# A change to a kernel

A Trainium2 kernel in raw Bass. Each change is traced through the code before it is run; then its result is given, and at the end why.

## The inputs

From the reference program:

~~~python
D_MODEL = 1024
BATCH = 1
SEQ = 512
DEPTH = 2
HEAD_DIM = 64
ROPE_THETA = 10000.0
EPS = 1e-6
NEG_INF = -1e30
Q_BLOCK = 128
MLA_HEADS = 4
MLA_Q_RANK = 256
MLA_KV_RANK = 128
MLA_NOPE = 64
MLA_ROPE = 32
MLA_V = 64
SWA_HEADS = 4
SWA_KV_HEADS = 2
SWA_WINDOW = 128
DIFF_HEADS = 4
DIFF_QK = 32
DIFF_V = 2 * DIFF_QK
HY_CH = 256
HY_ORDER = 2
HY_DIRS = 2
HY_SHORT = 3
HY_EMB = 33
HY_BANDS = (HY_EMB - 1) // 2
HY_FFN = 64
HY_TARGET = 1e-2
HY_MIN_DECAY = math.log(HY_TARGET) / 1.5
HY_MAX_DECAY = math.log(HY_TARGET) / 0.3
MLA_COLS = MLA_Q_RANK + MLA_KV_RANK + MLA_ROPE
SWA_COLS = (SWA_HEADS + 2 * SWA_KV_HEADS) * HEAD_DIM
DIFF_COLS = DIFF_HEADS * (4 * DIFF_QK + DIFF_V)
HY_COLS = (HY_ORDER + 1) * HY_CH
IN_COLS = MLA_COLS + SWA_COLS + DIFF_COLS + HY_COLS
D_MIX = MLA_HEADS * MLA_V + SWA_HEADS * HEAD_DIM + DIFF_HEADS * DIFF_V + HY_CH
N_GROUPS = 4
EXPERTS_PER_GROUP = 8
N_EXPERTS = N_GROUPS * EXPERTS_PER_GROUP
TOP_K = 2
D_EXPERT = 256
MOE_BLOCK = 128
~~~

The reference program's inputs, by name, type and shape:

~~~text
x: float32 [1, 512, 1024]
c: float32 [1, 1024]
positions: int32 [1, 512]
ln1_g: float32 [2, 1024]
ln2_g: float32 [2, 1024]
ada_w: float32 [2, 1024, 6144]
ada_b: float32 [2, 6144]
w_in: float32 [2, 1024, 2464]
mla_q_norm: float32 [2, 256]
mla_kv_norm: float32 [2, 128]
mla_w_uq: float32 [2, 256, 384]
mla_w_ukv: float32 [2, 128, 512]
swa_sink: float32 [2, 4]
diff_lambda: float32 [2, 4, 32]
diff_norm_g: float32 [2, 64]
hy_conv_w: float32 [2, 3, 768]
hy_conv_b: float32 [2, 768]
hy_w1: float32 [2, 33, 64]
hy_b1: float32 [2, 64]
hy_w2: float32 [2, 64, 64]
hy_b2: float32 [2, 64]
hy_w3: float32 [2, 64, 64]
hy_b3: float32 [2, 64]
hy_w4: float32 [2, 64, 1024]
hy_sin_freq: float32 [2, 3, 64]
hy_bias: float32 [2, 2, 256]
w_out: float32 [2, 1024, 1024]
router_g_w: float32 [2, 1024, 4]
router_g_b: float32 [2, 4]
router_e_w: float32 [2, 1024, 32]
router_e_b: float32 [2, 32]
moe_w_gate: float32 [2, 32, 1024, 256]
moe_w_up: float32 [2, 32, 1024, 256]
moe_w_down: float32 [2, 32, 256, 1024]
final_g: float32 [1024]
~~~

## The kernel

This version passes the check below. Parts that the changes do not touch are left out, as marked.

~~~python
from contextlib import ExitStack
import math
import numpy as np
import concourse.bass as bass
from concourse import mybir
F32 = mybir.dt.float32
I32 = mybir.dt.int32
ALU = mybir.AluOpType
ACT = mybir.ActivationFunctionType
X = mybir.AxisListType.X
P = 128
DEPTH, D, S = 2, 1024, 512
NT = S // P
KT = D // P
EPS = 1e-6
NEG = -1e30
# ... lines 17 to 25 left out
ADA = 768
N_ADA = 6 * D // ADA
NE, NG, EPG, F = 32, 4, 8, 256
TURN = [EPG * (i % NG) + i // NG for i in range(NE)]
CAP = 64
READ_AT = 24
EXTRA = 2 * S // CAP - 1
EMPTY = 4096.0
def host_constants():
# ... lines 35 to 54 left out
    tri = (q[:, None] < q[None, :]) * 1.0
# ... lines 56 to 60 left out
    out = {"k_dft": dft, "k_z": z[order].T, "k_window": window,
           "k_mask": mask, "k_inv": np.concatenate(inv)[None], "k_lam": np.array(lam), "k_tri": tri,
           "k_ident": np.eye(P), "k_misc": misc[None], "k_blocks": np.stack([block_id, block_at]), "k_empty": np.full((P, 2 * S * NE // P), EMPTY)}
    return {n: np.ascontiguousarray(a, dtype=np.float32) for n, a in out.items()}
def trunk(nc, a, out):
# ... lines 66 to 71 stand in the diff
    with ctx:
        def sb(name, shape, dt=F32):
            return ctx.enter_context(nc.sbuf_tensor(name, shape, dt))
        def sem(name):
            return ctx.enter_context(nc.semaphore(name))
# ... lines 77 to 79 left out
        x_tok = sb("x_tok", [P, NT, D])
        mod = sb("mod", [P, 4, D])
# ... lines 82 to 84 left out
        pr_r = sb("pr_r", [P, 3072])
        c_rep = sb("c_rep", [P, KT, 32])
        part = sb("part", [P, ADA])
        rope_t = sb("rope_t", [P, NT, 96])
        ident = sb("ident", [P, P])
# ... lines 90 to 96 stand in the diff
        def at(buf, off, *dims, rows=P):
            n = int(np.prod(dims))
            v = buf[0:rows, off:off + n]
            if len(dims) == 1:
                return v
            names = "abcd"[:len(dims)]
            return v.rearrange(f"p ({' '.join(names)}) -> p {' '.join(names)}", **{names[i]: dims[i] for i in range(len(dims))})
        small_at = [0]
# ... lines 105 to 111 stand in the diff
        def ar(off, *dims, rows=P):
            return at(big, ARENA + off, *dims, rows=rows)
# ... lines 114 to 134 left out
        hT = at(ht_r, 0, KT, S)
# ... lines 136 to 140 left out
        sh1, gsc1, ln1 = mod[:, 1, :], mod[:, 2, :], at(ydT.rearrange("p c s -> p (c s)"), 0, D)
# ... lines 142 to 145 left out
        h_tok = at(pr_r, 0, 2, D)
# ... lines 147 to 153 left out
        prob, probT = at(ht_r, 2 * S, PB, S), at(pr_r, 0, TB, S)
        ln2 = ar(12288, D)
        h2_tok = ar(12288 + D, NT, D)
        xg, yg = at(ht_r, 0, 4, S), at(ht_r, 2048, 4, S)
# ... lines 158 to 163 stand in the diff
            o = rt[0]
            rt[0] += int(np.prod(dims))
            assert rt[0] <= 3072, rt
            return at(mix_r, o, *dims, rows=rows)
        parts_room = rb(S)
        lg = rb(NT, 36)
        row_tab = at(pr_r, 1024, 2, NT, 3, NE)
        id_of, chosen, w_of = (row_tab[:, :, :, j] for j in range(3))
        m1, m2 = chosen[:, 0], chosen[:, 1]
        msum = rb(NT, NE)
        cum = rb(NT, NE)
# ... lines 175 to 186 stand in the diff
        block_id, block_at = rb(NE * 7), rb(NE * 7)
        o_idx, o_row = rb(2), rb(1)
        r_w = rb(KT, 36)
        r_b = rb(36)
        dest_i = sb("dest_i", [P, 2, NT], I32)
        slot_i = sb("slot_i", [P, NE], I32)
# ... lines 193 to 199 left out
        nss, nrs, f_s = sm(NT), sm(NT), sm(4)
        css, crs = sm(2 * NT), sm(2 * NT)
        lv = sm(P)
        mx, nm, rs = lv[:, 0:64], lv[:, 64:P], sm(64)
        c_sb, pos_f = lv[:, 0:KT], rs[:, 0:NT]
# ... lines 205 to 212 stand in the diff
        pos_i = sb("pos_i", [P, NT], I32)
        iota_c, iota_e = misc[:, 0:CAP], misc[:, 0:NE]
        desc8 = misc[:, CAP:CAP + EPG]
        bank = [ctx.enter_context(nc.psum_tensor(f"bank{i}", [P, 512], F32)) for i in range(8)]
        first_load, c_in, z_in, bias_in = (sem(n) for n in "first_load c_in z_in bias_in".split())
        sq_used, mods_in, job_done, job_taken_v, job_taken_a, sq_free = (
            sem(n) for n in "sq_used mods_in job_done job_taken_v job_taken_a sq_free".split())
        ada_stored, parts_in = sem("ada_stored"), sem("parts_in")
        fin_sq, fin_mid, fin_rs, fin_row = (sem(n) for n in "fin_sq fin_mid fin_rs fin_row".split())
        out_row = [sem(f"out_row{i}") for i in range(2)]
        table_dma = sem("table_dma")
        gathered = [sem(f"gathered{i}") for i in range(4)]
        scattered = [sem(f"scattered{i}") for i in range(4)]
        over_gathered, over_scattered = sem("over_gathered"), sem("over_scattered")
        ready_v, ready_a = sem("ready_v"), sem("ready_a")
        taken_v, taken_a = sem("taken_v"), sem("taken_a")
        v_step, a_step, g_step = sem("v_step"), sem("a_step"), sem("g_step")
        slot_full = [sem(f"slot_full{i}") for i in range(6)]
        hy_in, net_in, vec_in = (sem(n) for n in "hy_in net_in vec_in".split())
        x_in = [sem(f"x_in{t}") for t in range(NT)]
        dft_in, mod_in, ln2_in, mla_w_in, fill_in, rw_in, hot_ready, ov_i = (
            sem(n) for n in "dft_in mod_in ln2_in mla_w_in fill_in rw_in hot_ready ov_i".split())
# ... lines 235 to 240 stand in the diff
        css_ready, crs_ready, cn_ready = sem("css_ready"), sem("crs_ready"), sem("cn_ready")
        kpe_ready, ktok_ready, qr_ready, ropeb_ready, ropec_ready, padded = (
            sem(n) for n in "kpe_ready ktok_ready qr_ready ropeb_ready ropec_ready padded".split())
        nm_ready, swa_s, prob_b, diff_ready, lam_pre, lam_exp = (
# ... lines 245 to 252 stand in the diff
            sem("ov_" + n) for n in "w i2 x xt gu sil act at aT y yv t".split())
        x_stored, gate_ready, pairw_ready = (sem(n) for n in "x_stored gate_ready pairw_ready".split())
        waited = sem("waited")
        ones_set, ang_ready, rope_ready, tables_ready = (sem(n) for n in ("ones_set", "ang_ready", "rope_ready", "tables_ready"))
        c_ready, rep_ready, sines_ready, iota_ready, final_in = (
            sem(n) for n in "c_ready rep_ready sines_ready iota_ready final_in".split())
# ... lines 259 to 272 left out
            def bank(self, name):
                if self.n >= 4:
                    self.pe.wait_ge(self.taken, self.n - 3)
                number[in_layer[0], name] = (self.group, self.n)
                self.n += 1
                return bank[self.first + (self.n - 1) % 4]
# ... lines 279 to 281 left out
            def take(self, name):
                assert of(name)[1] == self.n, (name, of(name), self.n)
                self.n += 1
                self.eng.wait_ge(self.ready, self.n)
                return bank[self.first + (self.n - 1) % 4]
        def done(eng, name):
            g, n = of(name)
            eng.wait_ge(ready_v if g == "v" else ready_a, n + 1)
        def taken(eng, name):
            g, n = of(name)
            eng.wait_ge(taken_v if g == "v" else taken_a, n + 1)
# ... lines 293 to 354 left out
        EXPERT_SLOTS = [list(SIX) + [SIX[i % 4] for i in range(NE - 6)], [SIX[i % 6] for i in range(NE)]]
# ... lines 356 to 364 left out
        def before_in_slot(e):
            slots = EXPERT_SLOTS[in_layer[0]]
# ... lines 367 to 374 left out
        def chunk_used(eng, c):
            kind, which = c
# ... lines 377 to 406 left out
        def _(pe):
            def mm(o, l, r, start=True, stop=True):
                return nc.tensor.matmul(o, l, r, start=start, stop=stop)
            V = Products(pe, "v", 0, taken_v)
            A = Products(pe, "a", 4, taken_a)
            def layer(l):
# ... lines 413 to 475 left out
                else:
                    pe.wait_ge(parts_in, 16 * 3)
                    for c in range(3):
                        for half, (lo, n) in enumerate(((0, 512), (512, 256))):
                            mm(V.bank(f"m{c}{half}")[:, 0:n], ones[0:4, :], next_parts[c][:, lo:lo + n]).then_inc(ready_v, 1)
# ... lines 481 to 483 left out
                def filter_dft(name, w, m, rhs, kt0):
# ... lines 485 to 487 left out
                    last.then_inc(ready_v, 1)
# ... lines 489 to 491 left out
                def filter_sin(m):
                    filter_dft(f"fde{m}", sin_e, m, fdif_of[l], 0)
# ... lines 494 to 508 stand in the diff
                if l == 0:
# ... lines 510 to 629 left out
                for what, n in steps_of[l]:
# ... lines 631 to 643 left out
                    elif what == "T":
                        g, h, qt, ms = outs[n]
# ... lines 646 to 656 left out
                    elif what == "PV":
                        g, h, qt, ms = outs[n]
# ... lines 659 to 669 left out
                        last.then_inc(ready_v, 1)
# ... lines 671 to 675 left out
                for j in (0, 1, 4, 5, 2, 3):
                    if j == 2:
                        taken(pe, f"O{len(outs) - 1}")
                    b = A.bank(f"xT{j}")
# ... lines 680 to 730 stand in the diff
                def x_transpose(b, at_row):
                    for j in range(4):
                        rows = xg[:, at_row, :].rearrange("p (c j) -> p j c", j=4)[:, j]
# ... lines 734 to 742 left out
                def act_transpose(b):
                    for j in range(2):
                        rows = act_h[0:CAP, b, :].rearrange("p (f j) -> p j f", j=2)[:, j]
# ... lines 746 to 849 left out
        def _(sp):
# ... lines 851 to 857 left out
            def load_chunk(c, l):
                kind, which = c
                s = chunk_at[l, c][0]
                if kind in ("ada", "next"):
                    src = of_layer("ada_w", l + (kind == "next"))[:, which * ADA:(which + 1) * ADA]
                elif kind == "in":
                    lo, m = col0[which]
                    src = of_layer("w_in", l)[:, lo:lo + m]
                if kind == "out":
                    src = of_layer("w_out", l)[:, which * 512:(which + 1) * 512]
# ... lines 868 to 917 left out
            def layer(l):
# ... lines 919 to 937 left out
                def load_first(e):
                    s = EXPERT_SLOTS[l][e]
                    wg, wu, _ = expert_slot(s)
                    src = l * NE + TURN[e]
# ... lines 942 to 945 left out
                def load_down(e):
                    s = EXPERT_SLOTS[l][e]
                    src = l * NE + TURN[e]
# ... lines 949 to 958 left out
                def load_over_weights(e):
# ... lines 960 to 963 left out
                    sp.dma_start(wu, a["moe_w_up"].rearrange("l e d f -> (l e) d f")[bass.ds(ee, 1)].rearrange(
                        "a (p k) f -> (a p) k f", k=KT)).then_inc(ov_w, 16)
                    sp.dma_start(wd, a["moe_w_down"].rearrange("l e f d -> (l e) f d")[bass.ds(ee, 1)].rearrange(
                        "a (p j) d -> (a p) j d", j=2)).then_inc(ov_w, 16)
                for e in range(NE):
# ... lines 969 to 979 left out
                        chunk_used(sp, OUT[s])
# ... lines 981 to 990 stand in the diff
                        load_first(e)
# ... lines 992 to 1057 left out
        def _(act):
# ... lines 1059 to 1063 left out
            def layer(l):
# ... lines 1065 to 1104 left out
                for t in range(NT):
                    act.wait_ge(x_in[t], 16 * l + 16)
                    if t:
                        act.wait_ge(nss_ready, 2 * NT * l + t)
                    A_(sq_junk, x_tok[:, t, :], ACT.Square,
                       accum_out=nss[:, t:t + 1]).then_inc(nss_ready, 1)
                def evac(n):
                    t = n % NT
                    for half in range(2):
                        b = R.take(f"hT{n}{half}")
# ... lines 1115 to 1120 stand in the diff
                    evac(t)
                act.wait_ge(lam_pre, l + 1)
                A_(lexp, lred, ACT.Exp).then_inc(lam_exp, 1)
# ... lines 1124 to 1192 left out
                for what, n in steps_of[l]:
# ... lines 1194 to 1207 left out
                    elif what == "T":
                        g, h, qt, ms = outs[n]
# ... lines 1210 to 1220 left out
                d(ln2, row_of("ln2_g", l).broadcast_to([P, D])).then_inc(ln2_in, 16)
                d(r_w[:, :, 0:NG], of_layer("router_g_w", l).rearrange("(p k) g -> p k g", k=KT)).then_inc(rw_in, 16)
                d(r_w[:, :, NG:36], of_layer("router_e_w", l).rearrange("(p k) g -> p k g", k=KT)).then_inc(rw_in, 16)
                d(r_b[:, 0:NG], row_of("router_g_b", l).broadcast_to([P, NG])).then_inc(rw_in, 16)
# ... lines 1225 to 1240 stand in the diff
                    return A_(xT[:, b, :], bank[b][:, :], ACT.Copy)
                act.wait_ge(xt_done, NE * l + 1)
                x_evac(0).then_inc(xt_ready, 1)
                for e in range(NE):
# ... lines 1245 to 1248 left out
                    A_(sil[0:CAP, b, :], bank[2 + b][0:CAP, 0:F], ACT.Silu).then_inc(silu_ready, 1)
# ... lines 1250 to 1255 left out
                    if l + 1 < DEPTH:
# ... lines 1257 to 1260 left out
                        if job[0] == "square":
                            rows = slice(32 * job[1], 32 * job[1] + 32)
# ... lines 1263 to 1289 left out
            act.dma_start(gsc1, a["final_g"].rearrange("(a d) -> a d", a=1).broadcast_to([P, D])).then_inc(final_in, 16)
            for t in range(NT):
                act.wait_ge(x_in[t], 16 * (DEPTH + 1))
                A_(at(ht_r, t * D, D), x_tok[:, t, :], ACT.Square, accum_out=nss[:, t:t + 1]).then_inc(fin_sq, 1)
        @block.gpsimd
        def _(g):
            g.iota(tok_id, [[P, NT]], base=0, channel_multiplier=1, allow_small_or_imprecise_dtypes=True)
# ... lines 1297 to 1305 stand in the diff
            g.tensor_scalar(c_act, c_act, 1.0 / 32, None, ALU.mult).then_inc(c_ready, 1)
            g.wait_ge(c_ready, 2)
            g.tensor_copy(c_rep[:, :, :], c_act.unsqueeze(2).to_broadcast([P, KT, 32])).then_inc(rep_ready, 1)
            step = Steps(g, g_step)
            def layer(l):
                in_layer[0] = l
                def rstd(dst, src, inv_n, mul=1.0):
                    step(g.tensor_scalar(dst, src, inv_n, EPS, ALU.mult, ALU.add))
                    last = g.tensor_tensor(dst, dst, neghalf.to_broadcast(dst.shape), ALU.pow)
                    if mul != 1.0:
                        step(last)
                        last = g.tensor_scalar(dst, dst, mul, None, ALU.mult)
                    return last
                if l == 0:
                    taken(g, "fn")
                    rstd(f_s, f_s, 0.5 / 32, 2.0 / (2 * S)).then_inc(fscale, 1)
                for t in range(NT):
                    g.wait_ge(nss_ready, 2 * NT * l + t + 1)
                    rstd(nrs[:, t:t + 1], nss[:, t:t + 1], 1.0 / D).then_inc(nrs_ready, 1)
                for n in range(4):
                    g.wait_ge(cm_ready, 4 * l + n + 1)
                    c = cm[:, n % 2].rearrange("p f s (h c) -> p f s h c", h=2)
                    g.tensor_tensor(yv[:, n % 2, 0], c[:, 0, :, 0], c[:, 1, :, 1], ALU.subtract)
                    g.tensor_tensor(yv[:, n % 2, 1], c[:, 1, :, 0], c[:, 0, :, 1], ALU.add).then_inc(yv_ready, 1)
# ... lines 1330 to 1334 left out
                g.tensor_tensor(crs, crs, neghalf.to_broadcast(crs.shape), ALU.pow).then_inc(crs_ready, 1)
# ... lines 1336 to 1343 left out
                for n in range(B_MAPS, len(maps)):
                    _, h, qt, _ = maps[n]
                    w = band(qt)[1] - band(qt)[0]
                    done(g, f"T{out_of[n - PB]}")
                    if n == B_MAPS + NH * NT // 2:
                        g.wait_ge(dss_ready, l + 1)
                        rstd(drs, dss, 1.0 / 64).then_inc(drs_ready, 1)
                    g.tensor_copy(prob[:, n % PB, w:w + 1], sink[:, h:h + 1]).then_inc(sink_set, 1)
                for t in range(NT):
                    g.wait_ge(nss_ready, 2 * NT * l + NT + t + 1)
                    rstd(nrs[:, t:t + 1], nss[:, t:t + 1], 1.0 / D).then_inc(nrs_ready, 1)
                def table_rows(k):
                    for t in range(NT):
# ... lines 1357 to 1363 stand in the diff
                    if e >= 4:
                        g.wait_ge(xt_done, NE * l + e - 3)
# ... lines 1366 to 1425 left out
                        g.nop()
                with g.Else():
                    g.nop()
            for l in range(DEPTH):
                layer(l)
            for t in range(NT):
                g.wait_ge(fin_sq, t + 1)
                g.tensor_scalar(nrs[:, t:t + 1], nss[:, t:t + 1], 1.0 / D, EPS, ALU.mult, ALU.add).then_inc(fin_mid, 1)
                g.wait_ge(fin_mid, t + 1)
                g.tensor_tensor(nrs[:, t:t + 1], nrs[:, t:t + 1], neghalf, ALU.pow).then_inc(fin_rs, 1)
        @block.vector
        def _(v):
            TS, TT, STT = nc.vector.tensor_scalar, nc.vector.tensor_tensor, nc.vector.scalar_tensor_tensor
            INV2PI = 1.0 / (2 * math.pi)
            C1 = 6.28125
            C2 = float(np.float32(round((2 * math.pi - C1) * 2 ** 21)) / 2 ** 21)
            C3 = float(np.float32(2 * math.pi - C1 - C2))
            PI = 3.1415925
            def reduce_angle(step, y, k):
                step(TS(k, y, INV2PI, MAGIC, ALU.mult, ALU.add))
# ... lines 1446 to 1449 left out
            nc.vector.memset(ones[:, :], 1.0).then_inc(ones_set, 1)
# ... lines 1451 to 1453 left out
            def layer(l):
                in_layer[0] = l
                def took(ins):
                    ins.then_inc(taken_v, 1)
                    v.wait_ge(taken_v, V.n)
                dest = {0: sh1, 1: gsc1, 2: mod[:, 0, :], 3: mod[:, 1, :], 4: mod[:, 2, :], 5: mod[:, 3, :]}
                def mod_take(c):
                    parts = mod_parts(c)
                    for half in range(2):
# ... lines 1463 to 1468 left out
                        took(last)
                if l:
                    v.wait_ge(mod_in, 16 * 4 * (l + 1))
                    for c in range(3):
                        mod_take(c)
# ... lines 1474 to 1492 stand in the diff
                    for m in range(2):
                        b = V.take(f"f{kind}e{m}")
                        took(TT(even, b[:, :], scale, ALU.mult))
# ... lines 1496 to 1501 left out
                if l == 0:
# ... lines 1503 to 1517 left out
                    took(nc.vector.tensor_copy(f_s, b[:, 0:4]))
                    mod_take(2)
                    v.wait_ge(fscale, 1)
                    TT(f_tmp.rearrange("p (j n) -> p j n", j=4), ones[:, :].unsqueeze(1).to_broadcast([P, 4, P]),
                       f_s.unsqueeze(2).to_broadcast([P, 4, P]), ALU.mult).then_inc(srep_ready, 1)
                    step(TT(gsc1, gsc1, ln1, ALU.mult))
                    rows(0, gsc1, sh1)
                    b = V.take("fnb")
                    took(nc.vector.tensor_copy(s_b_of[l], b[:, :]))
                    rows(1, gsc1, sh1)
# ... lines 1528 to 1576 left out
                def rope(src, dst, heads, half, t, sig):
                    base = 0 if half == 16 else 32
# ... lines 1579 to 1656 left out
                for what, n in steps_of[l]:
# ... lines 1658 to 1672 left out
                    elif what == "K":
                            g, h, qt, ms = outs[n]
# ... lines 1675 to 1681 left out
                    elif what == "PV":
                        g, h, qt, ms = outs[n]
# ... lines 1684 to 1701 left out
                for half in range(2):
                    cols = slice(512 * half, 512 * half + 512)
                    for t in range(NT):
# ... lines 1705 to 1708 left out
                        took(TT(tmp, b[:, :], mod[:, 0, cols], ALU.mult))
                        last = TT(x_tok[:, t, cols], x_tok[:, t, cols], tmp, ALU.add)
# ... lines 1711 to 1784 stand in the diff
                g2 = mod[:, 3, 0:S]
                nc.vector.tensor_copy(g2[CAP:P], mod[CAP:P, 3, S:D]).then_inc(gate_ready, 1)
                v.wait_ge(rw_in, 96 * l + 16 * 6)
# ... lines 1788 to 1792 left out
                RED(o_code[:, 0:1], pick, X, ALU.add).then_inc(code_ready, 1)
# ... lines 1794 to 1841 left out
                for e in range(NE):
# ... lines 1843 to 1866 left out
                    if e - 1 in JOBS and JOBS[e - 1][0] == "sum" and l + 1 < DEPTH:
                        v.wait_ge(fscale, l + 2)
                        TT(f_acc.rearrange("p (j n) -> p j n", j=4), ones[:, :].unsqueeze(1).to_broadcast([P, 4, P]),
                           f_s.unsqueeze(2).to_broadcast([P, 4, P]), ALU.mult).then_inc(srep_ready, 1)
# ... lines 1871 to 1883 left out
                    v.nop()
            for l in range(DEPTH):
                layer(l)
            v.wait_ge(final_in, 16)
            for t in range(NT):
                v.wait_ge(fin_rs, t + 1)
                STT(out=x_tok[:, t, :], in0=x_tok[:, t, :], scalar=nrs[:, t:t + 1], in1=gsc1, op0=ALU.mult, op1=ALU.mult).then_inc(fin_row, 1)
_INS = ["x", "c", "positions", "ln1_g", "ln2_g", "ada_w", "ada_b", "w_in", "mla_q_norm", "mla_kv_norm",
        "mla_w_uq", "mla_w_ukv", "swa_sink", "diff_lambda", "diff_norm_g", "hy_conv_w", "hy_conv_b",
        "hy_w1", "hy_b1", "hy_w2", "hy_b2", "hy_w3", "hy_b3", "hy_w4", "hy_sin_freq", "hy_bias", "w_out",
# ... lines 1894 to 1907 left out
~~~

## The check

Each version is built for the chip and then run in the instruction-level simulator with its race detector on. The run must end, and the outputs must be finite and agree with the reference within bounds. A version can fail by a data race, a semaphore race, a deadlock, NaN or inf, wrong values, a read of memory that it has not written, or a refusal by the build. The simulator fills memory that was never written with NaN and refuses most reads of bytes that still belong to an earlier tile.

## Change 1, to the kernel above

~~~diff
--- before.py
+++ after.py
@@ -66,6 +66,7 @@
     h2_rows = nc.dram_tensor("h2_rows", (S, D), F32, kind="Internal").ap()
     x_rows = nc.dram_tensor("x_rows", (S, D), F32, kind="Internal").ap()
     ada_rows = nc.dram_tensor("ada_rows", (3, P, ADA), F32, kind="Internal").ap()
+    mod_rows = nc.dram_tensor("mod_rows", (1, 2, D), F32, kind="Internal").ap()
     slots_of = nc.dram_tensor("slots_of", (S * NE, 2), F32, kind="Internal").ap()
     half_rows = lambda rows: rows.rearrange("s (h d) -> (s h) d", h=2)
     ctx = ExitStack()
@@ -90,7 +91,7 @@
         ones = sb("ones", [P, P])
         tri = sb("tri", [P, P])
         mask = sb("mask", [P, 3 * P])
-        small = sb("small", [P, 672])
+        small = sb("small", [P, 696])
         over_row_i = sb("over_row_i", [P, 1], I32)
         over_i = sb("over_i", [1, 16], I32)
         tot_i = sb("tot_i", [1, 2], I32)
@@ -105,7 +106,7 @@
         def sm(n, rows=P):
             o = small_at[0]
             small_at[0] += n
-            assert small_at[0] <= 672, small_at
+            assert small_at[0] <= 696, small_at
             return small[0:rows, o:o + n]
         def slot(s, *dims):
             return at(big, s * SLOT, *dims)
@@ -158,6 +159,8 @@
         xT = at(pr_r, 0, 2, KT * CAP)
         sil, act_h, act_T = at(pr_r, 1024, 2, F), at(pr_r, 1536, 2, F), at(pr_r, 2048, 2, P)
         rank_is = at(pr_r, 2304, 2, NT, CAP)
+        rank_tmp = at(pr_r, 1792, 2, NT, NE)
+        shift_w, shift_sum = at(pr_r, 2560, KT, 36), at(pr_r, 2560 + KT * 36, 36)
         next_parts = [part[0:4, :], at(pr_r, 2304, ADA, rows=4), at(mix_r, 0, ADA, rows=4)]
         rt = [0]
         def rb(*dims, rows=P):
@@ -175,12 +178,12 @@
         r_tmp = rb(NT, NE)
         r_tmp2 = rb(NT, EPG)
         og, o1, o2, le = rb(NT, NG), rb(NT, EPG), rb(NT, EPG), rb(NT, EPG)
-        rd = rb(NT, NG)
+        rd, rd_e = rb(NT, NG), rb(NT, NG)
         gmax, pg, v1, v2, vd = (rb(NT) for _ in range(5))
         wgt = rb(2, NT)
         rank_f = rb(2, NT)
         dest_f = rb(2, NT)
-        slot_f, slot_w, pair_w = rb(NE), rb(NE), rb(2, NT, 2)
+        slot_w, pair_w = rb(NE), rb(2, NT, 2)
         cnt = rb(NE)
         flag, pos, pick = rb(NE * 7), rb(NE * 7), rb(NE * 7)
         o_code = rb(2)
@@ -205,8 +208,9 @@
         kap = sm(16)
         dss, drs = sm(16), sm(16)
         invf = sm(48)
-        tok_id = sm(NT)
-        half_id = sm(1)
+        tok_id, slot_base = sm(NT), sm(NT)
+        col_mod = sm(2 * KT)
+        half_id, empty_half = sm(1), sm(1)
         part_id = sm(1)
         over_tot, neghalf = sm(2), sm(1)
         misc = sb("misc", [P, CAP + EPG])
@@ -235,6 +239,7 @@
         sin_in, mlp_ready = sem("sin_in"), sem("mlp_ready")
         filt_ready, sq_ready, fscale, srep_ready = sem("filt_ready"), sem("sq_ready"), sem("fscale"), sem("srep_ready")
         nss_ready, nrs_ready, hrow_ready = sem("nss_ready"), sem("nrs_ready"), sem("hrow_ready")
+        gsc2_ready, mod_out, col_in, shift_ready = (sem(n) for n in "gsc2_ready mod_out col_in shift_ready".split())
         conv_mid, y_ready, cm_ready, yv_ready = (sem(n) for n in "conv_mid y_ready cm_ready yv_ready".split())
         sink_set = sem("sink_set")
         over_turned, over_read = sem("over_turned"), sem("over_read")
@@ -245,8 +250,8 @@
             sem(n) for n in "nm_ready swa_s prob_b diff_ready lam_pre lam_exp".split())
         dss_ready, drs_ready, mix_ready, x_ready = (sem(n) for n in "dss_ready drs_ready mix_ready x_ready".split())
         h2_stored = [sem("h2_stored0"), sem("h2_stored1")]
-        wtab_ready, e_in, e_out, m_ready, dest_ready, slots_ready, code_ready = (
-            sem(n) for n in "wtab_ready e_in e_out m_ready dest_ready slots_ready code_ready".split())
+        wtab_ready, e_in, e_out, m_ready, dest_ready, code_ready = (
+            sem(n) for n in "wtab_ready e_in e_out m_ready dest_ready code_ready".split())
         xt_done, xt_ready, gu_done, silu_ready, acth_ready, at_done, actT_ready, y_done, yg_ready = (
             sem(n) for n in "xt_done xt_ready gu_done silu_ready acth_ready at_done actT_ready y_done yg_ready".split())
         ov_w, ov_i2, ov_x, ov_xt, ov_gu, ov_sil, ov_act, ov_at, ov_aT, ov_y, ov_yv, ov_t = (
@@ -494,15 +499,15 @@
                     filter_dft(f"fdo{m}", sin_o, m, fdif_of[l], 2)
                 def transpose_rows(n):
                     t = n % NT
-                    pe.wait_ge(hrow_ready, 2 * NT * l + n + 1)
-                    src = h_tok[:, t % 2, :] if n < NT else h2_tok[:, t, :]
+                    if n < NT:
+                        pe.wait_ge(hrow_ready, 2 * NT * l + n + 1)
+                    else:
+                        pe.wait_ge(x_ready, NT * l + t + 1)
+                    src = h_tok[:, t % 2, :] if n < NT else x_tok[:, t, :]
                     for half in range(2):
                         b = A.bank(f"hT{n}{half}")
                         for j in range(4):
-                            if n < NT:
-                                rows = src.rearrange("p (c k) -> p k c", k=KT)[:, 4 * half + j]
-                            else:
-                                rows = src.rearrange("p (h c j) -> p h j c", h=2, j=4)[:, half, j]
+                            rows = src.rearrange("p (c k) -> p k c", k=KT)[:, 4 * half + j]
                             last = nc.tensor.transpose(b[:, j * P:(j + 1) * P], rows, ident[:, :])
                         last.then_inc(ready_a, 1)
                 filter_cos(0)
@@ -680,51 +685,58 @@
                     for t in range(NT):
                         last = nc.tensor.transpose(b[:, t * P:(t + 1) * P], mix_tok[:, t, j * P:(j + 1) * P], ident[:, :])
                     last.then_inc(ready_a, 1)
+                def logits(t):
+                    taken(pe, f"hT{NT + t}1")
+                    for k in range(KT):
+                        last = mm(lg_bank[:, t * 36:(t + 1) * 36], hT[:, k, t * P:(t + 1) * P], r_w[:, k, :], k == 0, k == KT - 1)
+                    return last
                 taken(pe, "xT3")
                 for half in range(2):
                     c = ("out", half)
                     chunk_wait(pe, c, l)
                     w = at(big, chunk_slot(c) * SLOT, KT, 512)
                     for t in range(NT):
+                        if half and t == NT - 1:
+                            lg_bank = bank[(V.n + 1) % 4]
+                            pe.wait_ge(taken_v, V.n - 2)
+                            logits(0)
+                            logits(1)
                         b = V.bank(f"w{half}{t}")
                         for k in range(KT):
+                            if half and t and k == 4:
+                                transpose_rows(NT + t - 1)
                             src = mixT[:, k, t * P:(t + 1) * P] if k < 6 else ydT[:, k - 6, t * P:(t + 1) * P]
                             last = mm(b[:, :], src, w[:, k, :], k == 0, k == KT - 1)
                         last.then_inc(ready_v, 1)
-                        if half and t >= 2:
-                            transpose_rows(NT + t - 2)
-                lg_bank = V.bank("lg")
-                def logits(t):
-                    taken(pe, f"hT{NT + t}1")
-                    for k in range(KT):
-                        last = mm(lg_bank[:, t * 36:(t + 1) * 36], hT[:, k, t * P:(t + 1) * P], r_w[:, k, :], k == 0, k == KT - 1)
-                    return last
-                pe.wait_ge(rw_in, 96 * l + 16 * 6)
-                logits(0)
-                transpose_rows(2 * NT - 2)
-                logits(1)
+                        if half and t == 1:
+                            pe.wait_ge(shift_ready, l + 1)
+                            mm(V.bank("shift")[:, 0:36], ones[:, :], shift_sum).then_inc(ready_v, 1)
+                assert V.bank("lg") is lg_bank
+                logits(2)
                 transpose_rows(2 * NT - 1)
-                logits(2)
                 logits(3).then_inc(ready_v, 1)
                 pe.wait_ge(m_ready, l + 1)
                 ms = msum.rearrange("p t e -> p (t e)")
                 b = V.bank("before")
-                mm(b[:, 0:P], tri[:, :], ms)
-                mm(b[:, P:2 * P], ones[:, :], ms).then_inc(ready_v, 1)
+                mm(b[:, 0:P], tri[:, :], ms, True, False)
+                for n in range(1, NT):
+                    last = mm(b[:, n * NE:P], ones[:, :], ms[:, 0:P - n * NE], False, n == NT - 1)
+                last.then_inc(ready_v, 1)
                 pe.wait_ge(hot_ready, l + 1)
                 b = V.bank("slots")
                 for k in range(2):
                     for t in range(NT):
                         for rows in (slice(0, CAP), slice(CAP, P)):
-                            last = mm(b[rows, 0:2 * NE], rank_is[:, k, t], row_tab[:, k, t, 0:2].rearrange("p j e -> p (j e)"),
-                                      k + t == 0, k + t == NT)
+                            last = mm(b[rows, 0:NE], rank_is[:, k, t], id_of[:, k, t], k + t == 0, k + t == NT)
                 last.then_inc(ready_v, 1)
                 pe.wait_ge(wtab_ready, l + 1)
                 b = V.bank("wslots")
                 for k in range(2):
                     for t in range(NT):
                         for rows in (slice(0, CAP), slice(CAP, P)):
-                            last = mm(b[rows, 0:NE], rank_is[:, k, t], w_of[:, k, t], k + t == 0, k + t == NT)
+                            mm(b[rows, 0:NE], rank_is[:, k, t], w_of[:, k, t], k + t == 0, k + t == NT)
+                for t in range(NT):
+                    last = mm(b[:, NE:2 * NE], ones[:, :], msum[:, t], t == 0, t == NT - 1)
                 last.then_inc(ready_v, 1)
                 pe.wait_ge(taken_v, V.n)
                 pe.wait_ge(taken_a, A.n)
@@ -981,10 +993,10 @@
                     elif s < 4:
                         done(sp, f"O{len(outs) - 1}")
                     elif s == 4:
-                        done(sp, f"hT{2 * NT - 1}1")
                         for i in range(2):
                             sp.wait_ge(h2_stored[i], 32 * l + 32)
                     else:
+                        done(sp, f"hT{2 * NT - 1}1")
                         sp.wait_ge(hrow_ready, 2 * NT * (l + 1))
                         sp.wait_ge(x_stored, 16 * NT * (l + 1))
                     if before_in_slot(e) is None:
@@ -1115,6 +1127,7 @@
                         A_(hT[:, 4 * half:4 * half + 4, t * P:(t + 1) * P], b[:, :].rearrange("p (k c) -> p k c", k=4),
                            ACT.Copy).then_inc(taken_a, 1)
                     if n >= NT:
+                        act.wait_ge(hrow_ready, 2 * NT * l + n + 1)
                         act.dma_start(h2_rows[t * P:(t + 1) * P, :], h2_tok[:, t, :]).then_inc(h2_stored[t % 2], 16)
                 act.wait_ge(nss_ready, 2 * NT * l + NT)
                 for t in range(NT):
@@ -1225,16 +1238,17 @@
                 d(r_b[:, NG:36], row_of("router_e_b", l).broadcast_to([P, NE])).then_inc(rw_in, 16)
                 d(block_id, a["k_blocks"][0:1, :].broadcast_to([P, NE * 7])).then_inc(rw_in, 16)
                 d(block_at, a["k_blocks"][1:2, :].broadcast_to([P, NE * 7])).then_inc(rw_in, 16)
+                act.wait_ge(gsc2_ready, l + 1)
+                act.dma_start(mod_rows, mod[0:1, 1:3, :]).then_inc(mod_out, 16)
+                act.wait_ge(mod_out, 16 * l + 16)
+                act.dma_start(col_mod.rearrange("p (j k) -> p j k", j=2), mod_rows[0].rearrange("j (p k) -> p j k", k=KT)).then_inc(col_in, 16)
                 for t in range(NT):
                     act.wait_ge(x_ready, NT * l + t + 1)
                     A_(h2_tok[:, t, :], x_tok[:, t, :], ACT.Square, accum_out=nss[:, t:t + 1]).then_inc(nss_ready, 1)
                     act.dma_start(x_rows[t * P:(t + 1) * P, :], x_tok[:, t, :]).then_inc(x_stored, 16)
-                    if t >= 2:
-                        evac(NT + t - 2)
-                evac(2 * NT - 2)
-                evac(2 * NT - 1)
+                    evac(NT + t)
                 act.wait_ge(e_in, 2 * l + 1)
-                A_(rd, rd, ACT.Exp).then_inc(e_out, 1)
+                A_(rd_e, rd, ACT.Exp).then_inc(e_out, 1)
                 act.wait_ge(e_in, 2 * l + 2)
                 A_(vd, vd, ACT.Exp).then_inc(e_out, 1)
                 def x_evac(b):
@@ -1297,9 +1311,12 @@
             g.iota(part_id, [[0, 1]], base=1, channel_multiplier=1, allow_small_or_imprecise_dtypes=True)
             g.memset(neghalf, -0.5)
             g.memset(over_tot, 0.0).then_inc(iota_ready, 1)
+            g.iota(slot_base, [[2 * P, NT]], base=-int(EMPTY), channel_multiplier=2, allow_small_or_imprecise_dtypes=True)
             g.wait_ge(iota_ready, 1)
+            g.memset(empty_half, EMPTY + 1.0)
             g.memset(half_id, 1.0).then_inc(iota_ready, 1)
             g.wait_ge(iota_ready, 2)
+            g.memset(empty_half[0:CAP], EMPTY)
             g.memset(half_id[0:CAP], 0.0).then_inc(iota_ready, 1)
             g.wait_ge(iota_ready, 3)
             g.wait_ge(c_ready, 1)
@@ -1357,7 +1374,7 @@
                         g.indirect_dma_start(out=slots_of, out_offset=bass.IndirectOffsetOnAxis(ap=dest_i[:, k, t:t + 1], axis=0),
                                              in_=pair_w[:, k, t], in_offset=None, bounds_check=S * NE - 1,
                                              oob_is_err=False).then_inc(table_dma, 16)
-                g.wait_ge(slots_ready, l + 1)
+                taken(g, "slots")
                 g.wait_ge(h2_stored[0], 32 * l + 32)
                 g.wait_ge(h2_stored[1], 32 * l + 32)
                 def gather(e):
@@ -1474,19 +1491,24 @@
                     step(TT(gsc1, gsc1, ln1, ALU.mult))
                 win = lambda t: window[:, t].unsqueeze(1).to_broadcast([P, 2, CH])
                 two = lambda ap: ap.rearrange("p (o c) -> p o c", o=2)
-                def rows(n, gsc, sh):
-                    t = n % NT
+                def scaled(n, gsc):
+                    step(TT(h_tok[:, n % 2, :], x_tok[:, n % NT, :], gsc, ALU.mult))
+                def shifted(n, sh):
+                    t, h = n % NT, h_tok[:, n % 2, :]
                     v.wait_ge(nrs_ready, 2 * NT * l + n + 1)
-                    h = h_tok[:, t % 2, :]
-                    step(STT(out=h, in0=x_tok[:, t, :], scalar=nrs[:, t:t + 1], in1=gsc, op0=ALU.mult, op1=ALU.mult))
                     if n < NT:
-                        TT(h, h, sh, ALU.add).then_inc(hrow_ready, 1)
+                        last = STT(out=h, in0=h, scalar=nrs[:, t:t + 1], in1=sh, op0=ALU.mult, op1=ALU.add)
                     else:
                         part_of = lambda ap: ap.rearrange("p (c h j) -> p h c j", h=2, j=4)
                         for half in range(2):
-                            last = TT(h2_tok[:, t, half * S:(half + 1) * S].rearrange("p (c j) -> p c j", j=4),
-                                      part_of(h)[:, half], part_of(sh)[:, half], ALU.add)
-                        last.then_inc(hrow_ready, 1)
+                            last = STT(out=h2_tok[:, t, half * S:(half + 1) * S].rearrange("p (c j) -> p c j", j=4),
+                                       in0=part_of(h)[:, half], scalar=nrs[:, t:t + 1], in1=part_of(sh)[:, half],
+                                       op0=ALU.mult, op1=ALU.add)
+                    last.then_inc(hrow_ready, 1)
+                def rows(t, gsc, sh):
+                    v.wait_ge(x_in[t], 16 * l + 16)
+                    scaled(t, gsc)
+                    shifted(t, sh)
                 def filter_evac(kind):
                     dst = {"c": fc, "d": fd}[kind]
                     even, odd, scale = f_even_of[l], f_odd_of[l], s_b_of[l]
@@ -1711,74 +1733,80 @@
                         if half:
                             last.then_inc(x_ready, 1)
                             if t:
-                                rows(NT + t - 1, mod[:, 2, :], mod[:, 1, :])
+                                shifted(NT + t - 1, mod[:, 1, :])
+                            v.wait_ge(x_ready, NT * l + t + 1)
+                            scaled(NT + t, mod[:, 2, :])
+                        if half and t == 0:
+                            v.wait_ge(col_in, 16 * l + 16)
+                            v.wait_ge(rw_in, 96 * l + 16 * 6)
+                            of_chunk = lambda j: col_mod[:, j * KT:(j + 1) * KT].unsqueeze(2).to_broadcast([P, KT, 36])
+                            step(TT(shift_w, r_w, of_chunk(0), ALU.mult))
+                            TT(r_w, r_w, of_chunk(1), ALU.mult)
+                            nc.vector.tensor_reduce(shift_sum, shift_w.rearrange("p k e -> p e k"), X, ALU.add).then_inc(shift_ready, 1)
+                        if half and t == 1:
+                            b = V.take("shift")
+                            took(TT(r_b, b[:, 0:36], r_b, ALU.add))
                     if half == 0:
                         v.wait_ge(ln2_in, 16 * l + 16)
-                        step(TT(mod[:, 2, :], mod[:, 2, :], ln2, ALU.mult))
-                rows(2 * NT - 1, mod[:, 2, :], mod[:, 1, :])
+                        TT(mod[:, 2, :], mod[:, 2, :], ln2, ALU.mult).then_inc(gsc2_ready, 1)
+                        v.wait_ge(gsc2_ready, l + 1)
+                shifted(2 * NT - 1, mod[:, 1, :])
                 RED = nc.vector.tensor_reduce
+                up = lambda ap, n: ap.unsqueeze(2).to_broadcast([P, NT, n])
+                both = lambda ap: ap.rearrange("p k t e -> p (k t) e")
+                twice = lambda ap: ap.unsqueeze(1).to_broadcast([P, 2, NT, NE])
+                of_group = lambda ap: ap.rearrange("p t (g x) -> p t g x", g=NG)
+                by_group = og.unsqueeze(3).to_broadcast([P, NT, NG, EPG])
                 b = V.take("lg")
-                v.wait_ge(rw_in, 96 * l + 16 * 6)
-                took(TT(lg, b[:, 0:NT * 36].rearrange("p (t e) -> p t e", t=NT), r_b.unsqueeze(1).to_broadcast([P, NT, 36]), ALU.add))
-                up = lambda ap, n: ap.unsqueeze(2).to_broadcast([P, NT, n])
-                def first_max(src, best, sel, n):
-                    step(RED(best, src, X, ALU.max))
-                    step(TT(sel, src, up(best, n), ALU.is_equal))
-                    step(TT(sel, sel, desc8[:, EPG - n:EPG].unsqueeze(1).to_broadcast([P, NT, n]), ALU.mult))
+                step(TT(lg, b[:, 0:NT * 36].rearrange("p (t e) -> p t e", t=NT), up(nrs, 36), ALU.mult))
+                took(TT(lg, lg, r_b.unsqueeze(1).to_broadcast([P, NT, 36]), ALU.add))
+                def first_of(sel, less, n):
+                    step(STT(out=sel, in0=less, scalar=0.0, in1=desc8[:, EPG - n:EPG].unsqueeze(1).to_broadcast([P, NT, n]),
+                             op0=ALU.is_equal, op1=ALU.mult))
                     step(RED(pg, sel, X, ALU.max))
                     step(TT(sel, sel, up(pg, n), ALU.is_equal))
-                first_max(lg[:, :, 0:NG], gmax, og, NG)
+                step(RED(gmax, lg[:, :, 0:NG], X, ALU.max))
                 TT(rd, lg[:, :, 0:NG], up(gmax, NG), ALU.subtract).then_inc(e_in, 1)
-                for t in range(NT):
-                    last = TT(r_tmp[:, t, :].rearrange("p (g x) -> p g x", g=NG), lg[:, t, NG:36].rearrange("p (g x) -> p g x", g=NG),
-                              og[:, t, :].unsqueeze(2).to_broadcast([P, NG, EPG]), ALU.mult)
-                step(last)
+                v.wait_ge(e_in, 2 * l + 1)
+                first_of(og, rd, NG)
+                step(TT(of_group(r_tmp), of_group(lg[:, :, NG:36]), by_group, ALU.mult))
                 step(RED(le, r_tmp.rearrange("p t (g x) -> p t x g", g=NG), X, ALU.add))
-                first_max(le, v1, o1, EPG)
-                step(STT(out=r_tmp2, in0=o1, scalar=NEG, in1=le, op0=ALU.mult, op1=ALU.add))
-                first_max(r_tmp2, v2, o2, EPG)
-                TT(vd, v2, v1, ALU.subtract).then_inc(e_in, 1)
+                step(RED(v1, le, X, ALU.max))
+                step(TT(r_tmp2, le, up(v1, EPG), ALU.subtract))
+                first_of(o1, r_tmp2, EPG)
+                step(STT(out=le, in0=o1, scalar=NEG, in1=le, op0=ALU.mult, op1=ALU.add))
+                step(RED(v2, le, X, ALU.max))
+                step(TT(r_tmp2, le, up(v2, EPG), ALU.subtract))
+                first_of(o2, r_tmp2, EPG)
                 for o, mk in ((o1, m1), (o2, m2)):
-                    for t in range(NT):
-                        last = TT(mk[:, t, :].rearrange("p (g x) -> p g x", g=NG), o[:, t, :].unsqueeze(1).to_broadcast([P, NG, EPG]),
-                                  og[:, t, :].unsqueeze(2).to_broadcast([P, NG, EPG]), ALU.mult)
+                    last = TT(of_group(mk), o.unsqueeze(2).to_broadcast([P, NT, NG, EPG]), by_group, ALU.mult)
                 step(last)
                 TT(msum, m1, m2, ALU.add).then_inc(m_ready, 1)
+                TT(vd, v2, v1, ALU.subtract).then_inc(e_in, 1)
+                TT(id_of, chosen, slot_base.unsqueeze(1).unsqueeze(3).to_broadcast([P, 2, NT, NE]), ALU.mult)
+                b = V.take("before")
+                cum_p = b[:, 0:P].rearrange("p (t e) -> p t e", t=NT)
+                step(TT(rank_tmp, chosen, twice(cum_p), ALU.mult))
+                step(RED(rank_f.rearrange("p k t -> p (k t)"), both(rank_tmp), X, ALU.add))
+                TT(both(rank_is), iota_c.unsqueeze(1).to_broadcast([P, 2 * NT, CAP]),
+                   rank_f.rearrange("p k t -> p (k t)").unsqueeze(2).to_broadcast([P, 2 * NT, CAP]), ALU.is_equal).then_inc(hot_ready, 1)
+                took(STT(out=cum, in0=cum_p, scalar=float(NE), in1=iota_e.unsqueeze(1).to_broadcast([P, NT, NE]), op0=ALU.mult, op1=ALU.add))
+                b = V.take("slots")
+                took(TS(slot_i[:, :], b[:, 0:NE], empty_half, None, ALU.add))
                 v.wait_ge(e_out, 2 * l + 2)
-                step(RED(gmax, rd, X, ALU.add))
+                step(RED(gmax, rd_e, X, ALU.add))
                 step(nc.vector.reciprocal(pg, gmax))
                 step(TS(v1, vd, 1.0, None, ALU.add))
                 step(nc.vector.reciprocal(v2, v1))
                 step(TT(wgt[:, 0], pg, v2, ALU.mult))
                 step(TT(wgt[:, 1], wgt[:, 0], vd, ALU.mult))
-                b = V.take("before")
-                low = b[:, 0:P].rearrange("p (t e) -> p t e", t=NT)
-                tot = b[:, P:2 * P].rearrange("p (t e) -> p t e", t=NT)
-                step(nc.vector.tensor_copy(cum, low))
-                for k in (3, 2, 1):
-                    step(TT(cum[:, NT - k:NT], cum[:, NT - k:NT], tot[:, 0:k], ALU.add))
-                for k, mk in ((0, m1), (1, m2)):
-                    step(TT(r_tmp, mk, cum, ALU.mult))
-                    step(RED(rank_f[:, k], r_tmp, X, ALU.add))
-                for k, mk in ((0, m1), (1, m2)):
-                    TT(rank_is[:, k], iota_c.unsqueeze(1).to_broadcast([P, NT, CAP]), up(rank_f[:, k], CAP), ALU.is_equal)
-                    last = TT(id_of[:, k], mk, up(tok_id, NE), ALU.mult)
-                last.then_inc(hot_ready, 1)
-                for k, mk in ((0, m1), (1, m2)):
-                    last = TT(w_of[:, k], mk, up(wgt[:, k], NE), ALU.mult)
-                last.then_inc(wtab_ready, 1)
-                took(RED(cnt, b[:, P:2 * P].rearrange("p (t e) -> p e t", t=NT), X, ALU.add))
-                b = V.take("slots")
-                step(TS(slot_f, b[:, NE:2 * NE], -EMPTY, EMPTY, ALU.mult, ALU.add))
-                took(STT(out=slot_f, in0=b[:, 0:NE], scalar=2.0, in1=slot_f, op0=ALU.mult, op1=ALU.add))
-                TS(slot_i[:, :], slot_f, half_id, None, ALU.add).then_inc(slots_ready, 1)
-                step(STT(out=cum, in0=cum, scalar=float(NE), in1=iota_e.unsqueeze(1).to_broadcast([P, NT, NE]), op0=ALU.mult, op1=ALU.add))
-                for k, mk in ((0, m1), (1, m2)):
-                    step(TT(r_tmp, mk, cum, ALU.mult))
-                    step(RED(dest_f[:, k], r_tmp, X, ALU.add))
+                TT(both(w_of), both(chosen), wgt.rearrange("p k t -> p (k t)").unsqueeze(2).to_broadcast([P, 2 * NT, NE]), ALU.mult).then_inc(wtab_ready, 1)
+                step(TT(rank_tmp, chosen, twice(cum), ALU.mult))
+                step(RED(dest_f.rearrange("p k t -> p (k t)"), both(rank_tmp), X, ALU.add))
                 nc.vector.tensor_copy(dest_i[:, :, :], dest_f).then_inc(dest_ready, 1)
                 b = V.take("wslots")
-                took(nc.vector.tensor_copy(slot_w, b[:, 0:NE]))
+                nc.vector.tensor_copy(slot_w, b[:, 0:NE])
+                took(nc.vector.tensor_copy(cnt, b[:, NE:2 * NE]))
                 nc.vector.tensor_copy(pair_w[:, 0, :, 0], tok_id)
                 nc.vector.tensor_copy(pair_w[:, 1, :, 0], tok_id)
                 nc.vector.tensor_copy(pair_w[:, :, :, 1], wgt).then_inc(pairw_ready, 1)
~~~

### Trace

1. The diff in order:
- `mod_rows` DRAM (1,2,D). `small` grows 672→696. pr_r views: `rank_tmp`, `shift_w`, `shift_sum`.
- `rd_e` joins `rd`; `slot_f` goes. New `slot_base`, `col_mod`, `empty_half`.
- Semaphores `gsc2_ready mod_out col_in shift_ready` come; `slots_ready` goes.
- PE: second transposes read `x_tok` after `x_ready`, inside the w products; new "shift" bank; early `lg_bank`; "before" accumulates; "slots" loses half its columns; "wslots" gains counts.
- SP: `done(hT71)` moves from slot 4 to slot 5.
- ACT: wait on `hrow_ready` before the h2 store, mod round trip, `evac(NT + t)` in the loop, Exp into `rd_e`.
- Pool: `slot_base`, `empty_half`; the gather waits `taken(g, "slots")`.
- DVE: `scaled`/`shifted`, folded router weights, rewritten routing.

2. Sizes. New `sm` words: 4+16+1=21, limit raised by 24. `rb` loses 32 and gains 16. In pr_r, `h_tok` is 0..2048, `row_tab` 1024..1792, `rank_tmp` 1792..2048, `rank_is` 2304..2816, `shift_w` 2560..2848, `shift_sum` 2848..2884. Do overlaps bite? `row_tab` and `rank_tmp` are written after the last `shifted` on DVE. `rank_is` overwrites `shift_w` only after DVE has taken "shift" and later banks. `act_h` covers `rank_tmp`, but its producer comes after the PE expert work, which follows "wslots". These close.

3. The folded router. `hT[c,k,tok] = x[tok, c*8+k]` by `"p (c k) -> p k c"`, and `r_w` is loaded as `"(p k) g -> p k g"`: the same order. `mod[0:1, 1:3, :]` is index 1 (dest 3, shift) then index 2 (scale times ln2). `col_mod` j=0 is shift, j=1 scale. So `shift_w = r_w*shift`, then `r_w *= scale`; ones times `shift_sum` sums over partitions and is added to `r_b`. Final `lg = bank*nrs + r_b`, equal to (x·g·rstd + shift)·w + b. Correct.

4. Is `r_w` complete when `logits(0)` reads it? The PE has lost its `rw_in` wait. DVE waits `rw_in` 96l+96 (six DMAs), writes `shift_w` under `step`, writes `r_w`, then the reduce carries `shift_ready`. The Trainium skill gives the Vector queue as strict FIFO, and the reduce follows the `r_w` write. The PE waits `shift_ready` l+1 at t=1, before t=3. Closed by that wait.

5. The mod round trip. `gsc2_ready` follows the ln2 multiply; ACT stores, waits `mod_out` 16l+16, loads, and DVE waits `col_in` 16l+16. Layer 1 reuses `mod_rows` and `col_mod` only after `gsc2_ready` 2, which DVE reaches after consuming layer 0's. DMA order rests on a full semaphore, as the skill's DMA page requires.

6. Bank counts. PE order in half 1: w10, w11, shift, w12, w13, lg. At t=3 before w13, the lg index is V.n+1, bank (V.n+1)%4, needing taken ≥ V.n-2; the code waits exactly that, and an assert follows. DVE takes w10, w11, shift, w12, w13, lg, before, slots, wslots: the same order, each with one `took`.

7. Can the new interleaving deadlock? In w11 at k=4 the PE transposes row 0: needs `x_ready` 4l+1, which DVE gives after w10. DVE then waits `col_in`, fed by ACT after `gsc2_ready`, with no PE dependence. ACT: Square(0), evac(4) takes hT4, then waits `hrow_ready` for `shifted(4)`. DVE runs that at t=1 after w11, needing `nrs_ready` from Square(0). Shift matmul follows `shift_ready`. w12 carries row 1 (`x_ready` 4l+2, given before the shift take). At t=3 `logits(1)` needs evac(5), after Square(1) and `shifted(4)`: available. w13 carries row 2, `x_ready` given after w12. `logits(2)` needs evac(6), behind `shifted(5)` at t=2: available. Row 3 transposes, evac(7) comes after evac(6)'s wait on `shifted(6)` at t=3. No cycle. The w accumulation is untouched, since transposes go to banks 4-7.

8. `h_tok` and `h2_tok`. scaled(4) uses half 0, scaled(5) half 1, and shifted(4) precedes scaled(6). Square writes `h2_tok[t]` as junk; `shifted` overwrites it after `nrs_ready`, which follows Square. The store waits `hrow_ready`. In the first norm, `rows` now reads x before the rstd wait, and a new `x_in` wait covers it. Any wait for PE reads of the reused `h_tok` halves lies with the left-out callers; the old `rows` had none in it either, so none was removed.

9. SP slot 4 without `done(hT71)`. `h2_stored` at 32l+32 includes the row 3 store, which ACT issues after taking both hT7 halves. The removed wait is therefore implied.

10. "before". The first matmul starts 128 columns; n=1..3 add ms[t-n] into columns n*32..128, with the bits already set there by the first. The skill's PSUM page says that without first_mm a set bit accumulates and last_mm has no effect. Column block t is tri·ms[t] plus the sum of earlier blocks, as before. In "wslots" the count group's first_mm clears bits, not data, after the weight group has finished.

11. Slots. `slot_base` = 2(p+128t)-4096; an occupied slot sums to 2·tok-4096, plus 4096 or 4097 gives 2·tok+half; an empty one gives 4096+half, as before. All are exact in fp32. `empty_half` full memset precedes the `iota_ready` 2 increment, and the [0:CAP] memset follows that wait. `slot_base` is written before later Pool work DVE waits on. `taken(g, "slots")` is carried by the write of `slot_i` itself.

12. Routing details. `first_of` compares differences with 0 and keeps the first maximum. `le` is masked by `o1*NEG` for v2. `rd` stays intact for DVE while ACT writes `rd_e`. `chosen` merges (k t): stride 4·96=384, regular. `hot_ready` sits on `rank_is`, after `id_of`; `wgt` is stepped before `w_of`. `v1`, `v2` are overwritten after `e_out` 2l+2. Each DVE operand pair has at most one PSUM tensor; free dims are at most three.

13. `cnt` and `slot_w` are both read out before the `took` on the last one. `nrs` is read by lg after `shifted(7)` waited for all four columns.

14. No fault found. The riskiest new access is the PE's read of scaled `r_w`, closed by `pe.wait_ge(shift_ready, l + 1)`; next is the staggered accumulation in "before", closed by the set bits. The forecast is a pass, with small residual doubt over left-out lines.

Verdict before the run: it passes the check (chance of passing: 84 in 100).

### Result

The version passed the check. It also gave the right result on a Trainium2 chip.

## Why change 1 passed

A near version was refused by the build:

~~~text
ValueError: I-7341: neuron-cc cannot compile the DMA traced at kernel.py:1242. Its destination access pattern on small is [[1, 1], [696, 128], [1, 8]] ([step, count] in elements, after Bass reshaped it to match the other side), starting at element 632. Dim 0 has a step of 1, but dim 0 on SB visits partitions, which are 696 elements apart in this tensor. To stay inside one partition, make that partition dim 0 with a count of 1 and put the steps in later dims, for example tile[p : p + 1, :].rearrange("o (a b) -> o a b", b=...). To visit several partitions, step a multiple of 696 elements, or issue one DMA for each step of dim 0.
[cut]
~~~

From that version to this one (the hunks that bear on the fault; 8 others are left out):

~~~diff
--- before.py
+++ after.py
@@ -67,4 +67,5 @@
     x_rows = nc.dram_tensor("x_rows", (S, D), F32, kind="Internal").ap()
     ada_rows = nc.dram_tensor("ada_rows", (3, P, ADA), F32, kind="Internal").ap()
+    mod_rows = nc.dram_tensor("mod_rows", (1, 2, D), F32, kind="Internal").ap()
     slots_of = nc.dram_tensor("slots_of", (S * NE, 2), F32, kind="Internal").ap()
     half_rows = lambda rows: rows.rearrange("s (h d) -> (s h) d", h=2)
@@ -238,6 +239,6 @@
         sin_in, mlp_ready = sem("sin_in"), sem("mlp_ready")
         filt_ready, sq_ready, fscale, srep_ready = sem("filt_ready"), sem("sq_ready"), sem("fscale"), sem("srep_ready")
-        nss_ready, hrow_ready = sem("nss_ready"), sem("hrow_ready")
-        gsc2_ready, col_in, shift_ready = (sem(n) for n in "gsc2_ready col_in shift_ready".split())
+        nss_ready, nrs_ready, hrow_ready = sem("nss_ready"), sem("nrs_ready"), sem("hrow_ready")
+        gsc2_ready, mod_out, col_in, shift_ready = (sem(n) for n in "gsc2_ready mod_out col_in shift_ready".split())
         conv_mid, y_ready, cm_ready, yv_ready = (sem(n) for n in "conv_mid y_ready cm_ready yv_ready".split())
         sink_set = sem("sink_set")
@@ -1239,7 +1240,7 @@
                 d(block_at, a["k_blocks"][1:2, :].broadcast_to([P, NE * 7])).then_inc(rw_in, 16)
                 act.wait_ge(gsc2_ready, l + 1)
-                for j in range(2):
-                    act.dma_start(col_mod[:, j * KT:(j + 1) * KT].unsqueeze(0),
-                                  mod[0:1, 1 + j, :].rearrange("a (p k) -> a p k", k=KT)).then_inc(col_in, 16)
+                act.dma_start(mod_rows, mod[0:1, 1:3, :]).then_inc(mod_out, 16)
+                act.wait_ge(mod_out, 16 * l + 16)
+                act.dma_start(col_mod.rearrange("p (j k) -> p j k", j=2), mod_rows[0].rearrange("j (p k) -> p j k", k=KT)).then_inc(col_in, 16)
                 for t in range(NT):
                     act.wait_ge(x_ready, NT * l + t + 1)
@@ -1730,5 +1738,5 @@
                             scaled(NT + t, mod[:, 2, :])
                         if half and t == 0:
-                            v.wait_ge(col_in, 32 * l + 32)
+                            v.wait_ge(col_in, 16 * l + 16)
                             v.wait_ge(rw_in, 96 * l + 16 * 6)
                             of_chunk = lambda j: col_mod[:, j * KT:(j + 1) * KT].unsqueeze(2).to_broadcast([P, KT, 36])
~~~

The place that could most easily break is the load of `col_mod`, which must spread one row's 1024 values over 128 partitions, eight per partition for each of two vectors. The kept form goes through DRAM. `act.dma_start(mod_rows, mod[0:1, 1:3, :])` stores the rows. After `act.wait_ge(mod_out, 16 * l + 16)` the load writes `col_mod.rearrange("p (j k) -> p j k", j=2)` from `mod_rows[0].rearrange("j (p k) -> p j k", k=KT)`. The destination's dim 0 is `p`, and the regrouping stands on the DRAM side, where partitions do not exist.

The near version instead wrote `col_mod[:, j * KT:(j + 1) * KT].unsqueeze(0)` straight from `mod[0:1, 1 + j, :]`. `unsqueeze(0)` puts a dim of count 1 in front, so the partition step of 696 falls to dim 1. The message prints exactly that: `[[1, 1], [696, 128], [1, 8]]` on `small`. The rule that dim 0 alone visits partitions comes from the message; the Trainium skill's DMA page agrees and warns that a later partition step lands in unrelated bytes. The refused form was not run.

The other printed difference, the semaphore `nrs_ready`, is not named by the message. With one load per layer, the wait became `v.wait_ge(col_in, 16 * l + 16)`.

The trace in hindsight. The forecast was right. Steps 3 and 5 decided the `col_mod` path: order `p*8+k`, then store, `mod_out`, load, `col_in`. Step 5 never tested the load's destination pattern, the point at which the near version was refused, and step 14 ranked the scaled `r_w` and "before" as riskiest instead. The recounted figures hold: 21 new words against 24, `shift_w` 2560 to 2848, lg needing taken ≥ V.n-2, stride 384. Step 4 rests on Vector FIFO order, with the increment on the following reduce. Step 8 leaves the PE's reads of `h_tok` in the first norm to left-out lines. The pass settles these doubts for the simulator, and the chip run gave the right result.

To carry over. When a change spreads one SBUF row over many partitions by DMA, write out the SBUF side's [step, count] list and check that the partition step is in dim 0, with any regrouping on the DRAM side and a full-count wait between store and load.
